# A change to a kernel

A Trainium2 kernel in Tile for eight cores. Each change is traced through the code before it is run; then its result is given, and at the end why.

## The inputs

From the reference program:

~~~python
D_MODEL = 1024
BATCH = 1
SEQ = 1024
DEPTH = 1
DEC_BATCH = 1
DEC_SEQ = 512
PAST_LEN = 128
D_S5 = D_MODEL // 2
S5_GROUP = 16
S5_GROUPS = D_S5 // S5_GROUP
S5_STATE = 64
N_DIR = 2
D_CONV = D_MODEL // 2
CONV_WIDTH = 3
N_MEM = 256
XATTN_HEADS = 4
XATTN_HEAD_DIM = D_MODEL // XATTN_HEADS
D_FF = -(-8 * D_MODEL // (3 * 256)) * 256
N_GATES = 2
D_IN = D_S5 + 3 * D_CONV + N_GATES * D_MODEL
EPS = 1e-6
DT_MIN = 1e-3
DT_MAX = 1e-1
kernel_name = "hybrid_s5_shortconv_memxattn_encoder"
~~~

The reference program's inputs, by name, type and shape, before any split over the cores:

~~~text
x_prompt: bfloat16 [1, 1024, 1024]
x_sample: bfloat16 [1, 512, 1024]
mem_prompt: bfloat16 [1, 256, 1024]
mem_sample: bfloat16 [1, 256, 1024]
norm_mix_g: bfloat16 [1, 1024]
w_in: bfloat16 [1, 1024, 4096]
b_gate: bfloat16 [1, 2048]
s5_a_re: bfloat16 [1, 2, 32, 64]
s5_a_im: bfloat16 [1, 2, 32, 64]
s5_log_dt: bfloat16 [1, 2, 32]
s5_b_re: bfloat16 [1, 2, 32, 64, 16]
s5_b_im: bfloat16 [1, 2, 32, 64, 16]
s5_c_re: bfloat16 [1, 2, 32, 16, 64]
s5_c_im: bfloat16 [1, 2, 32, 16, 64]
s5_d: bfloat16 [1, 512]
w_glu_a: bfloat16 [1, 512, 1024]
w_glu_b: bfloat16 [1, 512, 1024]
conv_w: bfloat16 [1, 3, 512]
w_conv_out: bfloat16 [1, 512, 1024]
w_o: bfloat16 [1, 1024, 1024]
norm_xattn_g: bfloat16 [1, 1024]
norm_mem_g: bfloat16 [1, 1024]
w_q: bfloat16 [1, 1024, 1024]
w_kv: bfloat16 [1, 1024, 2048]
w_xo: bfloat16 [1, 1024, 1024]
norm_ffn_g: bfloat16 [1, 1024]
w_gate_up: bfloat16 [1, 1024, 5632]
w_down: bfloat16 [1, 2816, 1024]
norm_final_g: bfloat16 [1024]
~~~

## The kernel

This version passes the check below. Parts that the changes do not touch are left out, as marked.

~~~python
import math
import ml_dtypes
import numpy as np
import concourse.bass as bass
from concourse import mybir
from concourse.libnrt import PhysicalAddress, get_dma_mask_from_physical, logical_to_physical_core_id
ALL = ("core_a", "core_b", "hbm")
F32 = mybir.dt.float32
BF16 = mybir.dt.bfloat16
FP16 = mybir.dt.float16
AF = mybir.ActivationFunctionType
ALU = mybir.AluOpType
EPS = 1e-6
GROUPS = [list(range(8))]
MAGIC = 12582912.0
TWO_PI = 6.283185
# ... lines 17 to 27 left out
def _consts():
    ident = np.eye(128, dtype=np.float32)
    eg = np.zeros((128, 4, 240), np.float32)
# ... lines 31 to 39 left out
    ones = np.ones((128, 128), np.float32)
    cb = np.concatenate([4.0 * ident, eg.reshape(128, -1), sel, ones], axis=1)
    kk = np.zeros((8, 18), np.float32)
# ... lines 43 to 47 left out
        kk[dg, 17] = 1
    kph = np.concatenate([np.arange(128), np.arange(64), np.arange(64), np.arange(128)]).astype(np.float32)
    m0 = (np.arange(128) < 64).astype(np.float32)
    cols = np.stack([m0, 1 - m0, -m0, m0 - 1, TWO_PI * (2 * m0 - 1), np.full(128, EPS)], 1)
    cf = np.concatenate([np.tile(kk.reshape(1, -1), (128, 1)), np.tile(kph[None], (128, 1)), cols], axis=1)
    hm = np.ones((8, 4), np.float32)
    hm[0, 0] = hm[0, 2] = 0
    hm[7, 1] = hm[7, 3] = 0
    return ident.astype(ml_dtypes.bfloat16), cb.astype(ml_dtypes.bfloat16), cf.astype(np.float32), hm
def kernel(tc, ins, outs):
    nc = tc.nc
    from contextlib import ExitStack
    with ExitStack() as st:
        st.enter_context(nc.allow_non_contiguous_dma(reason="small parameter loads"))
        st.enter_context(nc.allow_low_precision(reason="bf16 activations"))
        cst = st.enter_context(tc.tile_pool(name="cst", bufs=1))
        act = st.enter_context(tc.tile_pool(name="act", bufs=1))
        tmp = st.enter_context(tc.tile_pool(name="tmp", bufs=2))
        wring = st.enter_context(tc.tile_pool(name="wring", bufs=7))
        psp = st.enter_context(tc.tile_pool(name="psp", bufs=8, space=bass.MemoryType.PSUM))
        def psum(dt=F32):
            return psp.tile([128, 512] if dt == F32 else [128, 1024], dt, tag="ps", name="ps")
        rot = st.enter_context(tc.tile_pool(name="rot", bufs=5))
        class View:
            def __init__(self, ap):
                self.ap = ap
            def __getitem__(self, key):
                return self.ap[key]
        def shared(tag, shape, dt, cap):
            t = act.tile([128, cap], dt, tag=tag, name=tag)
            names = "abc"[: len(shape)]
            n = int(np.prod(shape))
            pat = f"p ({' '.join(names)}) -> p {' '.join(names)}"
            return View(t[:, 0:n].rearrange(pat, **dict(zip(names, shape))))
        def ring3(dt=BF16):
            t = rot.tile([128, 8, 192], BF16, tag="r3", name="r3")
            return t if dt == BF16 else View(t[:].bitcast(dt))
        V, S, G, P = nc.vector, nc.scalar, nc.gpsimd, nc.tensor
        pid = nc.sync.partition_id()
        idd = nc.inline_tensor(_consts()[0], name="id_const")
        cb_np, cf_np, hm_np = _consts()[1:]
        cbd = nc.inline_tensor(cb_np, name="cb_const")
        cfd = nc.inline_tensor(cf_np, name="cf_const")
        hmd = nc.inline_tensor(hm_np, name="hm_const")
        identt = cst.tile([128, 128], BF16, name="identt")
        cb = cst.tile([128, cb_np.shape[1]], BF16, name="cb")
        cf = cst.tile([128, cf_np.shape[1]], F32, name="cf")
        hm = cst.tile([4, 1], F32, name="hm")
        xt1 = act.tile([128, 1024], BF16, name="xt1")
        xt2 = act.tile([64, 1024], BF16, name="xt2")
        xt3 = act.tile([128, 1024], BF16, tag="xf0", name="xf0")
        prg = cst.tile([128, 128], BF16, name="prg")
        prm = cst.tile([128, 128], BF16, name="prm")
        ldc = cst.tile([128, 1], BF16, name="ldc")
# ... lines 102 to 104 left out
        warm = cst.tile([128, 512], BF16, name="warm")
        V.memset(warm[:], 0.0)
        nhalf = cst.tile([128, 4], F32, name="nhalf")
        ss12 = cst.tile([128, 2], F32, name="ss12")
        rr12 = cst.tile([128, 2], F32, name="rr12")
        V.memset(ss12[:], 1.0)
        V.memset(nhalf[:], -0.5)
        ur = act.tile([128, 8, 192], BF16, tag="ur", name="ur")
        ycr = act.tile([128, 8, 512], BF16, tag="ycr", name="ycr")
        U = act.tile([128, 4, 256], BF16, name="U")
        GCS = shared("gh", [8, 2, 256], BF16, 4224)
        bblk = act.tile([128, 8, 240], BF16, name="bblk")
        qT = act.tile([128, 8, 192], BF16, tag="qT", name="qT")
        w_in = ins["w_in"][0].rearrange("(k p) m -> p k m", p=128)
        def wblock(src_ap, shape, after=None):
            n = int(np.prod(shape))
            assert n <= 4096
            t = wring.tile([128, 4096], BF16, tag="w", name="w")
            if after is not None:
                V.tensor_copy(t[0:1, 0:1], after)
            v = t[:, 0:n]
            v = v.rearrange("p (a b) -> p a b", a=shape[0])
            nc.sync.dma_start(out=v, in_=src_ap)
# ... lines 128 to 198 stand in the diff
            def norm_T(xt, rows, dst, g, rr=None, mask=None, act_half=False, on_act=False):
                if rr is None:
                    ss = tmp.tile([128, 1], F32, tag="ss", name="ss")
                    square_sum(xt, rows, ss[0:rows])
                    rt = tmp.tile([128, 1], F32, tag="rr", name="rr")
                    rr = rt[0:rows, 0:1]
                    rsq(rr, ss[0:rows])
                if mask is not None:
                    V.tensor_tensor(rr[0:4], rr[0:4], mask, ALU.mult)
                dg_ = tmp.tile([128, 128], FP16, tag="dg_", name="dg_")
                if on_act:
                    S.mul(dg_[0:rows], ident[0:rows], rr)
                else:
                    V.tensor_scalar(dg_[0:rows], ident[0:rows], rr, None, ALU.mult)
                n = dst.shape[2]
                for q in range(2):
                    pt = psum()
                    for k in range(4):
                        P.matmul(pt[:, k * 128 : k * 128 + n], lhsT=xt[:, (q * 4 + k) * 128 : (q * 4 + k) * 128 + 128], rhs=dg_[0:rows, 0:n], start=True, stop=True)
                    pv = pt[:].rearrange("p (k t) -> p k t", k=4)[:, :, 0:n]
                    if g is None:
                        S.copy(dst[:, q * 4 : q * 4 + 4], pv)
                        continue
                    gs = g[:, q * 4 : q * 4 + 4]
                    if act_half and q == 1:
                        for k in range(4):
                            S.activation(dst[:, q * 4 + k], pv[:, k], AF.Copy, scale=gs[:, k : k + 1])
                    else:
                        V.tensor_tensor(dst[:, q * 4 : q * 4 + 4], pv, gs.unsqueeze(2).to_broadcast([128, 4, n]), ALU.mult)
            gcol = cst.tile([128, 5, 8], F32, name="gcol")
            pc = psum(BF16)
            P.transpose(pc[:, 0:8], prg[0:8, :], ident[0:8, 0:8])
            pw_ = psum()
            for i in range(3):
                P.matmul(pw_[:], lhsT=warm[:, 0:128], rhs=warm[:], start=True, stop=True)
            V.tensor_copy(gcol[:, 0, :], pc[:, 0:8])
# ... lines 235 to 240 stand in the diff
            usb = act.tile([128, 4, 192], BF16, name="usb")
            wu4 = w_u.rearrange("p k (c t) -> p k t c", t=4)
            for tp in range(2):
                ps = psum()
                for i in range(2):
                    t = tp * 2 + i
                    for k in range(8):
                        P.matmul(ps[:, i * 192 : i * 192 + 192], lhsT=wu4[:, k, t], rhs=xT[:, k, 0:192], start=(k == 0), stop=(k == 7))
                v = ps[:, 0:384].rearrange("p (t c) -> p t c", t=2)
                for i in range(2):
                    o = usb[:, tp * 2 + i].rearrange("p (s c) -> p c s", s=8)
                    V.tensor_copy(o[:, 0:16, :], v[:, i, 0:128].rearrange("p (c s) -> p c s", s=8))
                    V.tensor_copy(o[:, 16:24, :], v[:, i, 128:192].rearrange("p (c s) -> p c s", s=8))
            with tc.collective(replica_groups=GROUPS, shared_outs=[ur[0:64]], sems=1, stream="s5") as cc:
                inc = cc.remote_dma_broadcast_einops(
# ... lines 256 to 271 stand in the diff
            cT = act.tile([128, 2, 8, 16], F32, name="cT")
            V.tensor_copy(cT[:], pc[:, 0:256].rearrange("p (i d c) -> p i d c", i=2, d=8))
            bg, cw, dcol = pcol[:, 0:16], pcol[:, 16:28].rearrange("p (i k) -> p k i", i=3), pcol[:, 28:32]
            def small(name, n=8, dt=F32):
                return act.tile([128, n], dt, name=name)
            are, aim, ldt = s5c[:, 0:8], s5c[:, 8:16], s5c[:, 32:40]
            dt_, rho, tau, tr = small("dt_"), small("rho"), small("tau"), small("tr")
            S.activation(dt_[:], ldt, AF.Exp)
# ... lines 280 to 282 left out
            def frac(x, scratch):
                V.tensor_scalar(scratch, x, MAGIC, -MAGIC, ALU.add, ALU.add)
                V.tensor_tensor(x, x, scratch, ALU.subtract)
            frac(tau[:], tr[:])
# ... lines 287 to 289 left out
            V.tensor_tensor(EX, kk, rho[:].unsqueeze(2).to_broadcast([128, 8, 18]), ALU.mult)
            S.activation(EX, EX, AF.Exp)
            r8 = small("r8")
            S.activation(r8[:], rho[:], AF.Exp, scale=8.0)
            V.tensor_tensor(AN, kk, tau[:].unsqueeze(2).to_broadcast([128, 8, 18]), ALU.mult)
            frac(AN, tsc[:])
# ... lines 296 to 320 stand in the diff
            G.tensor_copy(D0[:], r8[:].unsqueeze(2).to_broadcast([128, 8, 192]))
            G.memset(D0[:, :, 0:1], 0.0)
            G.memset(D0[:, 0:4, 128:129], 0.0)
            G.memset(D0[:, 4:8, 64:65], 0.0)
            nr, den, fr, fi, q1, al, be, nal = (small(f"s_{i}") for i in range(8))
            c17, s17 = CS[:, :, 17], SN[:, :, 17]
            V.tensor_scalar(nr[:], c17, -1.0, None, ALU.add)
            V.tensor_tensor(den[:], are, are, ALU.mult)
            V.tensor_tensor(q1[:], aim, aim, ALU.mult)
            V.tensor_tensor(den[:], den[:], q1[:], ALU.add)
# ... lines 331 to 354 left out
            WST = act.tile([128, 8, 8, 16], BF16, name="WST")
            scb = act.tile([128, 8192], FP16, tag="kva", name="kva")
            scf = scb[:].bitcast(F32)
            w4a, w4b = (scf[:, i * 1152 : i * 1152 + 1024].rearrange("p (a b c) -> p a b c", a=8, b=8) for i in range(2))
            def bc_k(x, n):
                return x.unsqueeze(3).to_broadcast([128, 8, n, 16])
            def bc_p(x, n):
                return x.unsqueeze(2).to_broadcast([128, 8, n, 16])
# ... lines 363 to 370 stand in the diff
            V.scalar_tensor_tensor(UV[:, 0], C0, M0, UV[:, 4], ALU.mult, ALU.add)
            V.tensor_scalar(UV[:, 4], C0, NM1, None, ALU.mult)
            V.scalar_tensor_tensor(UV[:, 1], S0, NM0, UV[:, 4], ALU.mult, ALU.add)
            V.tensor_scalar(UV[:, 4], S0, NM0, None, ALU.mult)
# ... lines 375 to 388 stand in the diff
            def gates(blk, m0, tps=(0, 1)):
                for tp in tps:
                    ps = psum()
                    for i in range(2):
                        mm(ps[:, i * 192 : i * 192 + 192], blk, tp * 2 + i, xT[:, :, 0:192])
                    for i in range(2):
# ... lines 395 to 462 stand in the diff
                P.transpose(pw[:, dg * 128 : dg * 128 + 128], WST[:, dg].rearrange("p s c -> p (s c)"), ident)
# ... lines 464 to 470 stand in the diff
                for g in range(4):
                    dg = d * 4 + g
                    ps = psum()
                    for i in range(2):
                        lh = WS[:, dg, i * 64 : i * 64 + 128]
                        rhs = U[:, g, 0:192] if d == 0 else U[:, g, 191::-1]
                        P.matmul(ps[:, i * 192 : i * 192 + 192], lhsT=lh, rhs=rhs, start=True, stop=True)
                    ab = tmp.tile([128, 2, 192], BF16, tag="ab", name="ab")
                    V.tensor_tensor(ab[:], ps[:, 0:384].rearrange("p (i c) -> p i c", i=2), CSI[:, dg], ALU.mult)
                    V.tensor_tensor(srot[:, dg], ab[:, 0], ab[:, 1], ALU.add)
            for d in range(2):
                V.tensor_tensor_scan(
                    gst[:, d * 4 : d * 4 + 4].rearrange("p g c -> p (g c)"),
                    D0[:, d * 4 : d * 4 + 4].rearrange("p g c -> p (g c)"),
                    srot[:, d * 4 : d * 4 + 4].rearrange("p g c -> p (g c)"),
                    0.0, ALU.mult, ALU.add,
                )
                for g in range(4):
# ... lines 489 to 495 stand in the diff
                for i in (1, 2):
# ... lines 497 to 502 stand in the diff
                n = 0
                for s in range(8):
                    cf_ = CA[:, g].rearrange("p k c -> p (k c)")
                    P.matmul(
                        pm[:, g * 128 + s * 16 : g * 128 + 128], lhsT=bblk[:, g, (7 - s) * 16 : (7 - s) * 16 + 128], rhs=cf_[:, 0 : (8 - s) * 16],
# ... lines 508 to 510 left out
                for s in range(8):
                    cb_ = CA[:, 4 + g].rearrange("p k c -> p (k c)")
                    P.matmul(
                        pm[:, g * 128 : g * 128 + (s + 1) * 16], lhsT=bblk[:, 4 + g, (7 - s) * 16 : (7 - s) * 16 + 128], rhs=cb_[:, (8 - s) * 16 : 144],
                        start=False, stop=(s == 7), skip_group_check=True,
                    )
# ... lines 517 to 535 stand in the diff
                for g in range(4):
                    o = ps[:, g * 128 : g * 128 + 128]
                    P.matmul(o, lhsT=U[:, g, b * 128 : b * 128 + 128], rhs=Mi[:, g], start=True, stop=False)
                    for i, tab in ((0, CA), (1, CB)):
                        P.matmul(o, lhsT=GCS[:, g, i, b * 128 : b * 128 + 128], rhs=tab[:, g, 1:9].rearrange("p k c -> p (k c)"), start=False, stop=False)
                    for i, tab in ((0, CA), (1, CB)):
                        lh = GCS[:, 4 + g, i, b * 128 : b * 128 + 128]
                        P.matmul(o, lhsT=lh, rhs=tab[:, 4 + g, 0:8].rearrange("p k c -> p (k c)"), start=False, stop=(i == 1))
                y = act.tile([128, 512], BF16, name=nm)
                n = 128 if b == 0 else 64
                S.activation(
                    y[0:n].rearrange("q (g p s) -> q g s p", s=8, g=4),
                    ps[0:n].rearrange("q (g s p) -> q g s p", g=4, s=8),
                    AF.Gelu_apprx_tanh,
                )
                yout.append(y)
            with tc.collective(replica_groups=GROUPS, shared_outs=[ycr[:]], sems=1, stream="s5") as cc:
# ... lines 553 to 583 stand in the diff
                ps = psum()
                for fi_ in range(2):
                    ft = fp * 2 + fi_
                    for s in range(8):
                        P.matmul(
                            ps[:, fi_ * 192 + s * 24 : fi_ * 192 + s * 24 + 24],
                            lhsT=ycv[:, ft * 128 : ft * 128 + 128, s], rhs=sel24, start=True, stop=True,
                        )
                v = ps[:, 0:384].rearrange("p (f s c) -> p f c s", f=2, s=8)
                for o, c0, c1 in ((0, 0, 16), (128, 16, 24)):
                    n = (c1 - c0) * 8
# ... lines 595 to 600 stand in the diff
            pss = {}
            def steps(ps, tile, a, b):
                lo, hi, ops = tile
                for q in range(a, min(b, len(ops))):
                    w = ops[q][1].shape[-1]
                    o0 = ops[q][2] if len(ops[q]) > 2 else 0
                    P.matmul(ps[:, lo + o0 : lo + o0 + w], lhsT=ops[q][0], rhs=ops[q][1], start=(q == 0), stop=(q == len(ops) - 1), skip_group_check=True)
# ... lines 608 to 631 left out
        def dense(ws, rhs, m):
            blk, c = ws[m // 4], (m % 4) * 128
            return [(blk[:, k, c : c + 128], rhs[:, k]) for k in range(8)]
        def two(ps, n=192):
            return ps[:, 0 : 2 * n].rearrange("p (t c) -> p t c", t=2)
        with tc.manual_schedule(engines=ET_PE):
            wga = wblock(ins["w_glu_a"][0].rearrange("(k p) m -> p k m", p=128), (4, 1024))
            wgb = wblock(ins["w_glu_b"][0].rearrange("(k p) m -> p k m", p=128), (4, 1024))
            mg = ring3(FP16)
            def glu_evac(m):
                def f(ps):
# ... lines 643 to 645 left out
                    V.scalar_tensor_tensor(t1[:], tb[:], 1.0, ps[:, 0:192], ALU.add, ALU.mult)
                    V.scalar_tensor_tensor(t1[:], tg[:, m], 1.0, t1[:], ALU.add, ALU.mult)
                    V.tensor_tensor(mg[:, m], t1[:], cg[:, m], ALU.add)
                return f
            run(
                [
                    (
                        [(lo, lo + 192, [(w_[:, k, m * 128 : m * 128 + 128], yT[:, k]) for k in range(4)]) for lo, w_ in ((192, wgb), (0, wga))],
                        glu_evac(m),
                    )
                    for m in range(8)
# ... lines 657 to 663 stand in the diff
            sq = ring3()
            def wo_tile(i, m):
                ops = dense(wo, mg, m)
                ops.append((xt1[:, m * 128 : m * 128 + 128], ident4))
                ops.append((xt2[:, m * 128 : m * 128 + 128], ident4[0:64, 0:64], 128))
                return (i * 192, i * 192 + 192, ops[0:1] + ops[8:] + ops[1:8])
            def wo_evac(tp):
                def f(ps):
                    v = two(ps)
                    sl = slice(tp * 2, tp * 2 + 2)
                    V.tensor_tensor(hg[:, sl], v, gq[:, sl].unsqueeze(2).to_broadcast([128, 2, 192]), ALU.mult)
# ... lines 675 to 694 left out
            def scores(h):
# ... lines 696 to 707 left out
                for b in range(2):
                    S.activation(
                        pb_[:, b], sc[:, b * 256 : b * 256 + 256], AF.Exp,
                        bias=mx[:, b : b + 1], scale=ra[:, b : b + 1], accum_out=sm[:, b : b + 1],
# ... lines 712 to 806 left out
            for q in range(11):
                t = wring.tile([128, 4096], BF16, tag="w", name="w")
                blk = t[:].rearrange("p (k two m) -> p k two m", k=8, two=2)
# ... lines 810 to 830 left out
        def to_rank0(fo, n, gas, stream):
            bufs = [g_ for g_, _ in gas]
            with tc.collective(replica_groups=GROUPS, shared_outs=bufs, sems=1, stream=stream) as cc:
                for arm in tc.SwitchCoreId([mybir.EngineType.Pool], n=256):
# ... lines 835 to 837 left out
                    if rank == 0:
                        cc.wait_entry_barrier(synchronizes=bufs)
                        inc = sum(bin(get_dma_mask_from_physical(core(k), core(0))).count("1") for k in range(1, 8))
                        cc.wait_inc(cc.sems[0], inc * len(gas), acquire=bufs)
                    else:
                        to = PhysicalAddress.from_phys(core(0), node_id=arm.node_id_4)
                        for g_, sl in gas:
                            cc.remote_dma(
                                g_[:, rank, :], fo[0:n, sl], remote_sem=cc.sems[0], pid=to.pnc, routing_id=to.rid,
                                dma_engine_mask=get_dma_mask_from_physical(core(rank), core(0)),
                            )
        gb0 = act.tile([128, 8192], FP16, tag="kva", name="kva")
        gb1 = act.tile([128, 8, 512], BF16, tag="ycr", name="ycr")
# ... lines 851 to 922 left out
        with tc.manual_schedule(engines=ET_PE):
            finish(2)
        send(2)
~~~

## The check

Each version is built for the chip and then run in the instruction-level simulator with its race detector on. The run must end, and the outputs must be finite and agree with the reference within bounds. A version can fail by a data race, a semaphore race, a deadlock, NaN or inf, wrong values, a read of memory that it has not written, or a refusal by the build. The simulator fills memory that was never written with NaN and refuses most reads of bytes that still belong to an earlier tile. Tile gives a tile its slot at its first write; tiles of one tag take their slots in the order in which the code first writes them, while other ready work may be reordered; a deadlock over slots is found when the kernel is built. The race detector takes semaphore waits and drains, with what follows from them, as order. Queue order serves between TensorE's matmuls and transposes, except in the row-tile case below; on another engine it does not order a compute instruction's write after an earlier compute instruction's read, whatever the distance. It also counts as data races, when nothing orders them, two engines on one PSUM bank and 32-partition quadrant, reads included; two matmuls from different row tiles of one tiling mode into one bank and quadrant; and two Pool instructions in which different Q7 cores both read or both write the same 16 partitions, the cores being counted from each operand's start partition. A wait on an engine's compute instruction covers its earlier compute instructions. Most reads of SBUF or PSUM bytes last written under another tensor's name are refused, padding included.

## Change 1, to the kernel above

~~~diff
--- before.py
+++ after.py
@@ -128,71 +128,70 @@
             return v
         brw = cst.tile([128, 2, 8, 16], BF16, name="brw")
         crw = cst.tile([128, 2, 2, 64], BF16, name="crw")
-        for i, nm in enumerate(["s5_a_re", "s5_a_im"]):
-            nc.scalar.dma_start(
-                out=prm[i * 8 : i * 8 + 8, :].rearrange("r (h n) -> r h n", h=2),
-                in_=ins[nm][0].rearrange("d g n -> (d g) n").unsqueeze(1).to_broadcast([8, 2, 64]),
-            )
-        G.dma_start(out=ldc[32:40, :], in_=ins["s5_log_dt"][0].rearrange("d (g o) -> (d g) o", o=1))
-        G.dma_start(out=prm[40:56, :], in_=ins["b_gate"][0].rearrange("(k p) -> k p", p=128))
-        G.dma_start(out=prm[56:68, :], in_=ins["conv_w"][0].rearrange("i (k p) -> (i k) p", p=128))
-        G.dma_start(
-            out=prm[68:72, :].rearrange("g (s p) -> g s p", s=8),
-            in_=ins["s5_d"][0].rearrange("(g p) -> g p", p=16).unsqueeze(1).to_broadcast([4, 8, 16]),
-        )
-        for i, nm in enumerate(["s5_c_re", "s5_c_im"]):
-            G.dma_start(
-                out=crw[:, i],
-                in_=ins[nm][0].rearrange("d g p n -> (d g p) n").unsqueeze(1).to_broadcast([128, 2, 64]),
-            )
+        E = mybir.EngineType
+        def rsq(out, ss, n=1024):
+            V.tensor_scalar(out, ss, 1.0 / n, EPS, ALU.mult, ALU.add)
+            G.tensor_tensor(out, out, nhalf[0 : out.shape[0], 0 : out.shape[1]], ALU.pow)
         xp, xs = ins["x_prompt"][0], ins["x_sample"][0]
         nc.sync.dma_start(out=xt1[:], in_=xp[bass.ds(pid * 128, 128), :])
         nc.sync.dma_start(out=xt2[:], in_=xs[bass.ds(pid * 64, 64), :])
-        sq1 = tmp.tile([128, 1024], BF16, tag="sqj", name="sqj", bufs=1)
-        S.activation(sq1[:], xt1[:], AF.Square, accum_out=ss12[:, 0:1])
-        V.scalar_tensor_tensor(U[0:64].rearrange("p a b -> p (a b)"), xt2[:], 1.0, xt2[:], ALU.mult, ALU.mult, accum_out=ss12[0:64, 1:2])
-        V.tensor_scalar(rr12[:], ss12[:], 1.0 / 1024, EPS, ALU.mult, ALU.add)
-        G.tensor_tensor(rr12[:], rr12[:], nhalf[:, 0:2], ALU.pow)
-        for i, nm in enumerate(["s5_b_re", "s5_b_im"]):
-            for h in range(2):
-                G.dma_start(out=brw[h * 64 : h * 64 + 64, i], in_=ins[nm][0].rearrange("d g n p -> n (d g) p"))
-        for i, nm in enumerate(["norm_xattn_g", "norm_mem_g", "norm_ffn_g", "norm_final_g"]):
-            src = ins[nm] if nm == "norm_final_g" else ins[nm][0]
-            G.dma_start(out=prg[8 + i * 8 : 16 + i * 8, :], in_=src.rearrange("(k p) -> k p", p=128))
-        nc.scalar.dma_start(out=identt[:], in_=idd[:, :])
-        nc.scalar.dma_start(out=prg[0:8, :], in_=ins["norm_mix_g"][0].rearrange("(k p) -> k p", p=128))
+        for i, (src, row) in enumerate([(xp, (pid * 128 + 1023) % 1024), (xp, (pid * 128 + 128) % 1024), (xs, (pid * 64 + 511) % 512), (xs, (pid * 64 + 64) % 512)]):
+            nc.sync.dma_start(out=xt3[i : i + 1, :], in_=src[bass.ds(row, 1), :])
+        nc.sync.dma_start(out=hm[:], in_=hmd[bass.ds(pid, 1), :].rearrange("a p -> p a"))
         wub = wring.tile([128, 4096], BF16, tag="w", name="w")
         w_u = wub[:].rearrange("p (a b) -> p a b", a=8)
         for i in range(2):
             nc.sync.dma_start(out=w_u[:, i * 4 : i * 4 + 4], in_=w_in[:, i * 4 : i * 4 + 4, 0:512])
         nc.sync.dma_start(out=cf[:], in_=cfd[:, :])
-        nc.sync.dma_start(out=xt3[0:1, :], in_=xp[bass.ds((pid * 128 + 1023) % 1024, 1), :])
-        nc.sync.dma_start(out=xt3[1:2, :], in_=xp[bass.ds((pid * 128 + 128) % 1024, 1), :])
-        nc.sync.dma_start(out=xt3[2:3, :], in_=xs[bass.ds((pid * 64 + 511) % 512, 1), :])
-        nc.sync.dma_start(out=xt3[3:4, :], in_=xs[bass.ds((pid * 64 + 64) % 512, 1), :])
-        nc.sync.dma_start(out=hm[:], in_=hmd[bass.ds(pid, 1), :].rearrange("a p -> p a"))
-        G.memset(ur[64:128].bitcast(F32), 0.0)
-        G.memset(ycr[:].bitcast(F32), 0.0)
-        G.memset(U[:, :, 192:256], 0.0)
-        G.memset(GCS[:, :, :, 192:256], 0.0)
-        G.memset(GCS[:, 0:4, :, 0:1], 0.0)
-        G.memset(GCS[:, 4:8, :, 191:192], 0.0)
-        G.memset(bblk[:].bitcast(F32), 0.0)
-        w_g2 = [wblock(w_in[:, :, 3072:3584], (8, 512))]
-        w_g2.append(wblock(w_in[:, :, 3584:4096], (8, 512)))
-        ident, ident4 = identt[:], cb[:, 0:128]
-        eg = cb[:, 128:1088].rearrange("q (g c) -> q g c", g=4)
-        sel24, ones = cb[:, 1088:1112], cb[:, 1112:1240]
-        kk = cf[:, 0:144].rearrange("q (d k) -> q d k", d=8)
-        kph = cf[:, 144:528].rearrange("q (d c) -> q d c", d=2)
-        M0, M1, NM0, NM1, SG2PI, EPSC = (cf[:, 528 + i : 529 + i] for i in range(6))
-        with tc.manual_schedule(engines={mybir.EngineType.PE}):
+        w_gc = wblock(w_in[:, :, 1536:2048], (8, 512))
+        w_xc = wblock(w_in[:, :, 512:1024], (8, 512))
+        nc.sync.dma_start(out=cb[:], in_=cbd[:, :])
+        with tc.manual_schedule(engines={E.PE, E.Pool, E.Activation}):
+            nc.scalar.dma_start(out=identt[:], in_=idd[:, :])
+            nc.scalar.dma_start(out=prg[0:8, :], in_=ins["norm_mix_g"][0].rearrange("(k p) -> k p", p=128))
+            for i, nm in enumerate(["s5_a_re", "s5_a_im"]):
+                nc.scalar.dma_start(
+                    out=prm[i * 8 : i * 8 + 8, :].rearrange("r (h n) -> r h n", h=2),
+                    in_=ins[nm][0].rearrange("d g n -> (d g) n").unsqueeze(1).to_broadcast([8, 2, 64]),
+                )
+            G.dma_start(out=ldc[32:40, :], in_=ins["s5_log_dt"][0].rearrange("d (g o) -> (d g) o", o=1))
+            G.dma_start(out=prm[40:56, :], in_=ins["b_gate"][0].rearrange("(k p) -> k p", p=128))
+            G.dma_start(out=prm[56:68, :], in_=ins["conv_w"][0].rearrange("i (k p) -> (i k) p", p=128))
+            G.dma_start(
+                out=prm[68:72, :].rearrange("g (s p) -> g s p", s=8),
+                in_=ins["s5_d"][0].rearrange("(g p) -> g p", p=16).unsqueeze(1).to_broadcast([4, 8, 16]),
+            )
+            G.memset(ur[64:128].bitcast(F32), 0.0)
+            sq1 = tmp.tile([128, 1024], BF16, tag="sqj", name="sqj", bufs=1)
+            ss3 = cst.tile([128, 1], F32, name="ss3")
+            rr3 = cst.tile([128, 1], F32, name="rr3")
+            S.activation(warm[:, 3:4], nhalf[:, 0:1], AF.Square)
+            S.activation(sq1[:], xt1[:], AF.Square, accum_out=ss12[:, 0:1])
+            V.scalar_tensor_tensor(U[0:64].rearrange("p a b -> p (a b)"), xt2[:], 1.0, xt2[:], ALU.mult, ALU.mult, accum_out=ss12[0:64, 1:2])
+            rsq(rr12[:], ss12[:])
+            sq3_ = tmp.tile([128, 1024], BF16, tag="sqj", name="sqj", bufs=1)
+            S.activation(sq3_[:], xt3[:], AF.Square, accum_out=ss3[:])
+            for i, nm in enumerate(["s5_c_re", "s5_c_im"]):
+                G.dma_start(
+                    out=crw[:, i],
+                    in_=ins[nm][0].rearrange("d g p n -> (d g p) n").unsqueeze(1).to_broadcast([128, 2, 64]),
+                )
+            rsq(rr3[:], ss3[:])
+            for i, nm in enumerate(["s5_b_re", "s5_b_im"]):
+                for h in range(2):
+                    G.dma_start(out=brw[h * 64 : h * 64 + 64, i], in_=ins[nm][0].rearrange("d g n p -> n (d g) p"))
+            for i, nm in enumerate(["norm_xattn_g", "norm_mem_g", "norm_ffn_g", "norm_final_g"]):
+                src = ins[nm] if nm == "norm_final_g" else ins[nm][0]
+                G.dma_start(out=prg[8 + i * 8 : 16 + i * 8, :], in_=src.rearrange("(k p) -> k p", p=128))
+            ident, ident4 = identt[:], cb[:, 0:128]
+            eg = cb[:, 128:1088].rearrange("q (g c) -> q g c", g=4)
+            sel24, ones = cb[:, 1088:1112], cb[:, 1112:1240]
+            kk = cf[:, 0:144].rearrange("q (d k) -> q d k", d=8)
+            kph = cf[:, 144:528].rearrange("q (d c) -> q d c", d=2)
+            M0, M1, NM0, NM1, SG2PI, EPSC = (cf[:, 528 + i : 529 + i] for i in range(6))
             pw_ = psum()
-            for i in range(12):
+            for i in range(11):
                 P.matmul(pw_[:], lhsT=warm[:, 0:128], rhs=warm[:], start=True, stop=True)
-            def rsq(out, ss, n=1024):
-                V.tensor_scalar(out, ss, 1.0 / n, EPS, ALU.mult, ALU.add)
-                G.tensor_tensor(out, out, nhalf[0 : out.shape[0], 0 : out.shape[1]], ALU.pow)
             def square_sum(xt, rows, ss):
                 sqj = tmp.tile([128, 1024], BF16, tag="sqj", name="sqj", bufs=1)
                 S.activation(sqj[0:rows], xt, AF.Square, accum_out=ss)
@@ -235,6 +234,13 @@
             xT = act.tile([128, 8, 196], FP16, name="xT")
             norm_T(xt1[:], 128, xT[:, :, 0:128], gcol[:, 0, :], rr=rr12[:, 0:1], act_half=True)
             norm_T(xt2[:], 64, xT[:, :, 128:192], gcol[:, 0, :], rr=rr12[0:64, 1:2], act_half=True)
+            V.tensor_copy(prm[32:40, :], ldc[32:40, 0:1].to_broadcast([8, 128]))
+            s5c = cst.tile([128, 40], F32, name="s5c")
+            pcol = cst.tile([128, 32], F32, name="pcol")
+            pc = psum(BF16)
+            P.transpose(pc[:, 0:128], prm[:], ident)
+            V.tensor_copy(s5c[:], pc[:, 0:40])
+            V.tensor_copy(pcol[:], pc[:, 40:72])
             def mm(ps_ap, blk, m, rhs, kts=8):
                 for k in range(kts):
                     P.matmul(ps_ap, lhsT=blk[:, k, m * 128 : m * 128 + 128], rhs=rhs[:, k, :], start=(k == 0), stop=(k == kts - 1))
@@ -256,16 +262,12 @@
                     ur[0:64], usb[:], remote_sem=cc.sems[0], rearrange="R (S p) t c -> S (t p) R c"
                 )
                 cc.wait_inc(cc.sems[0], inc, acquire=[ur[0:64]])
-            norm_T(xt3[:], 128, xT[:, :, 192:196], gcol[:, 0, :], mask=hm[:])
-            V.tensor_copy(prm[32:40, :], ldc[32:40, 0:1].to_broadcast([8, 128]))
-            s5c = cst.tile([128, 40], F32, name="s5c")
-            pc = psum(BF16)
-            P.transpose(pc[:, 0:64], prm[0:64, :], ident[0:64, 0:64])
-            V.tensor_copy(s5c[:], pc[:, 0:40])
-            pcol = cst.tile([128, 32], F32, name="pcol")
-            pc = psum(BF16)
-            P.transpose(pc[:, 0:128], prm[:], ident)
-            V.tensor_copy(pcol[:], pc[:, 40:72])
+            norm_T(xt3[:], 128, xT[:, :, 192:196], gcol[:, 0, :], rr=rr3[:], mask=hm[:])
+            w_gb = wblock(w_in[:, :, 1024:1536], (8, 512), after=usb[0:1, 3, 191:192])
+            w_g2 = [wblock(w_in[:, :, 3072:3584], (8, 512))]
+            w_g2.append(wblock(w_in[:, :, 3584:4096], (8, 512)))
+            w_g0a = wblock(w_in[:, :, 2048:2560], (8, 512))
+            w_g0b = wblock(w_in[:, :, 2560:3072], (8, 512))
             pc = psum(BF16)
             for i in range(2):
                 P.transpose(pc[:, i * 128 : i * 128 + 128], crw[:, i].rearrange("p a n -> p (a n)"), ident)
@@ -296,25 +298,11 @@
             tau8 = small("tau8")
             V.tensor_scalar(tau8[:], tau[:], 8.0, None, ALU.mult)
             frac(tau8[:], tr[:])
-            PA = shared("sc1", [8, 192], F32, 1536)
-            PB = shared("sc0", [8, 192], F32, 1536)
-            for d in range(2):
-                V.tensor_tensor(
-                    PA[:, d * 4 : d * 4 + 4], kph[:, d].unsqueeze(1).to_broadcast([128, 4, 192]),
-                    tau8[:, d * 4 : d * 4 + 4].unsqueeze(2).to_broadcast([128, 4, 192]), ALU.mult,
-                )
-            frac(PA[:], PB[:])
             S.activation(SN, AN, AF.Sin, scale=TWO_PI)
             S.activation(CS, AN, AF.Sin, scale=TWO_PI / 2)
             CSI = act.tile([128, 8, 2, 192], BF16, name="CSI")
-            S.activation(PB[:], PA[:], AF.Sin, scale=TWO_PI / 2)
-            S.activation(CSI[:, :, 1, :], PA[:], AF.Sin, scale=SG2PI)
-            S.activation(PB[:], PB[:], AF.Square)
             S.activation(CS, CS, AF.Square)
             V.tensor_scalar(CS, CS, -2.0, 1.0, ALU.mult, ALU.add)
-            V.tensor_scalar(CSI[:, :, 0, :], PB[:], -2.0, 1.0, ALU.mult, ALU.add)
-            V.memset(CSI[:, 0:4, :, 127:128], 0.0)
-            V.memset(CSI[:, 4:8, :, 63:64], 0.0)
             V.tensor_tensor(CS, CS, EX, ALU.mult)
             V.tensor_tensor(SN, SN, EX, ALU.mult)
             D0 = act.tile([128, 8, 192], F32, name="D0")
@@ -363,8 +351,6 @@
             V.tensor_tensor(w4a[:], bc_k(X, 8), bc_p(brw[:, 0], 8), ALU.mult)
             V.tensor_tensor(w4b[:], bc_k(Y, 8), bc_p(brw[:, 1], 8), ALU.mult)
             V.tensor_tensor(WST[:], w4a[:], w4b[:], ALU.add)
-            G.tensor_copy(bblk[:, 0:4, 112:128], WST[:, 0:4, 7, :])
-            G.tensor_copy(bblk[:, 4:8, 112:128], WST[:, 4:8, 0, :])
             C0, S0 = CS[:, :, 0:9], SN[:, :, 0:9]
             UV = act.tile([128, 5, 8, 9], F32, name="UV")
             V.tensor_scalar(UV[:, 4], S0, NM1, None, ALU.mult)
@@ -375,14 +361,68 @@
             V.scalar_tensor_tensor(UV[:, 2], C0, M1, UV[:, 4], ALU.mult, ALU.add)
             V.tensor_scalar(UV[:, 4], S0, NM1, None, ALU.mult)
             V.scalar_tensor_tensor(UV[:, 3], C0, NM0, UV[:, 4], ALU.mult, ALU.add)
+            PA = shared("sc1", [8, 192], F32, 1536)
+            PB = shared("sc0", [8, 192], F32, 1536)
+            for d in range(2):
+                V.tensor_tensor(
+                    PA[:, d * 4 : d * 4 + 4], kph[:, d].unsqueeze(1).to_broadcast([128, 4, 192]),
+                    tau8[:, d * 4 : d * 4 + 4].unsqueeze(2).to_broadcast([128, 4, 192]), ALU.mult,
+                )
+            frac(PA[:], PB[:])
             CA = act.tile([128, 8, 9, 16], BF16, name="CA")
             CB = act.tile([128, 8, 9, 16], BF16, name="CB")
             c4a = scf[:, 2304:3456].rearrange("p (a b c) -> p a b c", a=8, b=9)
-            c4b = scf[:, 0:1152].rearrange("p (a b c) -> p a b c", a=8, b=9)
-            for dst, iu, iv in ((CA, 0, 1), (CB, 2, 3)):
+            c4b = ycr[:].rearrange("p a b -> p (a b)").bitcast(F32)[:, 0:1152].rearrange("p (a b c) -> p a b c", a=8, b=9)
+            def ctable(dst, iu, iv):
                 G.tensor_tensor(c4a[:], bc_k(UV[:, iu], 9), bc_p(cT[:, 0], 9), ALU.mult)
                 G.tensor_tensor(c4b[:], bc_k(UV[:, iv], 9), bc_p(cT[:, 1], 9), ALU.mult)
                 G.tensor_tensor(dst[:], c4a[:], c4b[:], ALU.add)
+            gcs = act.tile([128, 4, 196], FP16, tag="zc", name="zc")
+            xcs = act.tile([128, 4, 196], FP16, name="xcs")
+            for blk, dst in ((w_gc, gcs), (w_xc, xcs)):
+                for tp in range(2):
+                    pg = psum()
+                    for i in range(2):
+                        mm(pg[:, i * 196 : i * 196 + 196], blk, tp * 2 + i, xT)
+                    S.copy(dst[:, tp * 2 : tp * 2 + 2], pg[:, 0:392].rearrange("p (t c) -> p t c", t=2))
+            z = act.tile([128, 4, 196], FP16, name="z")
+            for o, i0, n in ((1, 0, 128), (131, 128, 64)):
+                G.tensor_tensor(z[:, :, o : o + n], xcs[:, :, i0 : i0 + n], gcs[:, :, i0 : i0 + n], ALU.mult)
+            for j, o in enumerate((0, 129, 130, 195)):
+                G.tensor_tensor(z[:, :, o : o + 1], xcs[:, :, 192 + j : 193 + j], gcs[:, :, 192 + j : 193 + j], ALU.mult)
+            cw2 = act.tile([128, 4, 3], F32, name="cw2")
+            V.tensor_scalar(cw2[:], cw, 2.0, None, ALU.mult)
+            ctable(CA, 0, 1)
+            S.activation(PB[:], PA[:], AF.Sin, scale=TWO_PI / 2)
+            S.activation(CSI[:, :, 1, :], PA[:], AF.Sin, scale=SG2PI)
+            S.activation(PB[:], PB[:], AF.Square)
+            V.tensor_scalar(CSI[:, :, 0, :], PB[:], -2.0, 1.0, ALU.mult, ALU.add)
+            V.memset(CSI[:, 0:4, :, 127:128], 0.0)
+            V.memset(CSI[:, 4:8, :, 63:64], 0.0)
+            cvin = act.tile([128, 4, 192], FP16, name="cvin")
+            gbs = act.tile([128, 4, 192], FP16, name="gbs")
+            for tp in range(2):
+                pb = psum()
+                for i in range(2):
+                    mm(pb[:, i * 192 : i * 192 + 192], w_gb, tp * 2 + i, xT[:, :, 0:192])
+                S.copy(gbs[:, tp * 2 : tp * 2 + 2], pb[:, 0:384].rearrange("p (t c) -> p t c", t=2))
+            G.memset(U[:, :, 192:256], 0.0)
+            for g in range(4):
+                ps = psum()
+                for s in range(8):
+                    P.matmul(
+                        ps[:, 0:192].rearrange("p (r c) -> p r c", r=8), lhsT=eg[:, g, (7 - s) * 16 : (7 - s) * 16 + 128],
+                        rhs=ur[:, :, s * 24 : s * 24 + 24], start=(s == 0), stop=(s == 7),
+                    )
+                v = ps[:, 0:192].rearrange("p (r c) -> p r c", r=8)
+                S.copy(U[:, g, 0:128].rearrange("p (r c) -> p r c", r=8), v[:, :, 0:16])
+                S.copy(U[:, g, 128:192].rearrange("p (r c) -> p r c", r=8), v[:, :, 16:24])
+            G.memset(GCS[:, :, :, 192:256], 0.0)
+            G.memset(GCS[:, 0:4, :, 0:1], 0.0)
+            G.memset(GCS[:, 4:8, :, 191:192], 0.0)
+            G.memset(bblk[:].bitcast(F32), 0.0)
+            G.tensor_copy(bblk[:, 0:4, 112:128], WST[:, 0:4, 7, :])
+            G.tensor_copy(bblk[:, 4:8, 112:128], WST[:, 4:8, 0, :])
             hbg = act.tile([128, 16], F32, name="hbg")
             V.tensor_scalar(hbg[:], bg, 0.5, None, ALU.mult)
             tg = act.tile([128, 16, 192], FP16, name="tg")
@@ -395,68 +435,6 @@
                         m = m0 + tp * 2 + i
                         S.activation(tg[:, m], ps[:, i * 192 : i * 192 + 192], AF.Tanh, bias=hbg[:, m : m + 1], scale=0.5)
             gates(w_g2[0], 8)
-            gates(w_g2[1], 12)
-            w_gc = wblock(w_in[:, :, 1536:2048], (8, 512))
-            w_xc = wblock(w_in[:, :, 512:1024], (8, 512), after=usb[0:1, 3, 191:192])
-            nc.sync.dma_start(out=cb[:], in_=cbd[:, :])
-            w_gb = wblock(w_in[:, :, 1024:1536], (8, 512))
-            pgs = [psum(), psum()]
-            for tp in range(2):
-                pg = pgs[tp]
-                for i in range(2):
-                    mm(pg[:, i * 196 : i * 196 + 196], w_gc, tp * 2 + i, xT)
-            z = act.tile([128, 4, 196], FP16, name="z")
-            for tp in range(2):
-                px, pg = psum(), pgs[tp]
-                for i in range(2):
-                    mm(px[:, i * 196 : i * 196 + 196], w_xc, tp * 2 + i, xT)
-                xc = tmp.tile([128, 2, 196], FP16, tag="xc", name="xc")
-                S.copy(xc[:], px[:, 0:392].rearrange("p (t c) -> p t c", t=2))
-                pgv = pg[:, 0:392].rearrange("p (t c) -> p t c", t=2)
-                zz = z[:, tp * 2 : tp * 2 + 2]
-                for o, i0, n in ((1, 0, 128), (131, 128, 64)):
-                    V.tensor_tensor(zz[:, :, o : o + n], xc[:, :, i0 : i0 + n], pgv[:, :, i0 : i0 + n], ALU.mult)
-                zh = zz[:, :, 0:1]
-                for j, o in enumerate((0, 129, 130, 195)):
-                    V.tensor_tensor(zz[:, :, o : o + 1], xc[:, :, 192 + j : 193 + j], pgv[:, :, 192 + j : 193 + j], ALU.mult)
-            cw2 = act.tile([128, 4, 3], F32, name="cw2")
-            V.tensor_scalar(cw2[:], cw, 2.0, None, ALU.mult)
-            cvin = act.tile([128, 4, 192], FP16, name="cvin")
-            gbs = act.tile([128, 4, 192], FP16, name="gbs")
-            for tp in range(2):
-                pb = psum()
-                for i in range(2):
-                    mm(pb[:, i * 192 : i * 192 + 192], w_gb, tp * 2 + i, xT[:, :, 0:192])
-                S.copy(gbs[:, tp * 2 : tp * 2 + 2], pb[:, 0:384].rearrange("p (t c) -> p t c", t=2))
-            pc = psum(BF16)
-            P.transpose(pc[:, 0:128], prg[:], ident)
-            V.tensor_copy(gcol[:, 1:5, :], pc[:, 8:40].rearrange("p (i k) -> p i k", i=4))
-            gq = act.tile([128, 8], F32, name="gq")
-            V.tensor_scalar(gq[:], gcol[:, 1, :], 0.25, None, ALU.mult)
-            w_g0a = wblock(w_in[:, :, 2048:2560], (8, 512))
-            w_g0b = wblock(w_in[:, :, 2560:3072], (8, 512))
-            mtb = wring.tile([128, 4096], BF16, tag="w", name="w")
-            mtv = mtb[:].rearrange("p (i f) -> p i f", i=4)
-            for i in range(2):
-                nc.sync.dma_start(
-                    out=mtv[:, i * 2 : i * 2 + 2, :], in_=ins["mem_prompt" if i == 0 else "mem_sample"][0].rearrange("(i p) f -> p i f", p=128)
-                )
-            mt = [mtv[:, i] for i in range(4)]
-            wkvb = wring.tile([128, 4096], BF16, tag="w", name="w")
-            wkv = wkvb[:, 0:2048].rearrange("p (k two m) -> p k two m", k=8, two=2)
-            w_kv = ins["w_kv"][0].rearrange("(k p) m -> p k m", p=128)
-            nc.sync.dma_start(out=wkv[:, :, 0, :], in_=w_kv[:, :, bass.ds(pid * 128, 128)])
-            nc.sync.dma_start(out=wkv[:, :, 1, :], in_=w_kv[:, :, bass.ds(pid * 128 + 1024, 128)])
-            for g in range(4):
-                ps = psum()
-                for s in range(8):
-                    P.matmul(
-                        ps[:, 0:192].rearrange("p (r c) -> p r c", r=8), lhsT=eg[:, g, (7 - s) * 16 : (7 - s) * 16 + 128],
-                        rhs=ur[:, :, s * 24 : s * 24 + 24], start=(s == 0), stop=(s == 7),
-                    )
-                v = ps[:, 0:192].rearrange("p (r c) -> p r c", r=8)
-                S.copy(U[:, g, 0:128].rearrange("p (r c) -> p r c", r=8), v[:, :, 0:16])
-                S.copy(U[:, g, 128:192].rearrange("p (r c) -> p r c", r=8), v[:, :, 16:24])
             WS = act.tile([128, 8, 192], BF16, name="WS")
             pw = psum(BF16)
             for dg in range(8):
@@ -464,7 +442,14 @@
             pwv = pw[:].rearrange("p (d c) -> p d c", d=8)
             S.copy(WS[:, :, 0:128], pwv)
             V.tensor_copy(WS[:, :, 128:192], pwv[:, :, 0:64])
-            gates(w_g0a, 0, (0,))
+            gates(w_g2[1], 12)
+            ctable(CB, 2, 3)
+            G.memset(ycr[:].bitcast(F32), 0.0)
+            pc = psum(BF16)
+            P.transpose(pc[:, 0:128], prg[:], ident)
+            V.tensor_copy(gcol[:, 1:5, :], pc[:, 8:40].rearrange("p (i k) -> p i k", i=4))
+            gq = act.tile([128, 8], F32, name="gq")
+            V.tensor_scalar(gq[:], gcol[:, 1, :], 0.25, None, ALU.mult)
             srot = ring3()
             gst = ring3()
             for d in range(2):
@@ -489,7 +474,6 @@
                     dg = d * 4 + g
                     o = GCS[:, dg, :, 1:192] if d == 0 else GCS[:, dg, :, 190::-1]
                     V.tensor_tensor(o, gst[:, dg, 0:191].unsqueeze(1).to_broadcast([128, 2, 191]), CSI[:, dg, :, 0:191], ALU.mult)
-            gates(w_g0a, 0, (1,))
             zc = act.tile([128, 4, 194], FP16, name="zc")
             for k in range(4):
                 V.tensor_scalar(zc[:, k], z[:, k, 0:194], cw2[:, k, 0:1], None, ALU.mult)
@@ -497,6 +481,29 @@
                     V.scalar_tensor_tensor(zc[:, k], z[:, k, i : i + 194], cw2[:, k, i : i + 1], zc[:, k], ALU.mult, ALU.add)
             V.tensor_tensor(cvin[:, :, 0:128], zc[:, :, 0:128], gbs[:, :, 0:128], ALU.mult)
             V.tensor_tensor(cvin[:, :, 128:192], zc[:, :, 130:194], gbs[:, :, 128:192], ALU.mult)
+            mtb = wring.tile([128, 4096], BF16, tag="w", name="w")
+            mtv = mtb[:].rearrange("p (i f) -> p i f", i=4)
+            for i in range(2):
+                nc.sync.dma_start(
+                    out=mtv[:, i * 2 : i * 2 + 2, :], in_=ins["mem_prompt" if i == 0 else "mem_sample"][0].rearrange("(i p) f -> p i f", p=128)
+                )
+            mt = [mtv[:, i] for i in range(4)]
+            wkvb = wring.tile([128, 4096], BF16, tag="w", name="w")
+            wkv = wkvb[:, 0:2048].rearrange("p (k two m) -> p k two m", k=8, two=2)
+            w_kv = ins["w_kv"][0].rearrange("(k p) m -> p k m", p=128)
+            nc.sync.dma_start(out=wkv[:, :, 0, :], in_=w_kv[:, :, bass.ds(pid * 128, 128)])
+            nc.sync.dma_start(out=wkv[:, :, 1, :], in_=w_kv[:, :, bass.ds(pid * 128 + 1024, 128)])
+            w_cv = wblock(ins["w_conv_out"][0].rearrange("(k p) m -> p k m", p=128), (4, 1024))
+            gates(w_g0a, 0)
+            mss = cst.tile([128, 4], F32, name="mss")
+            mrr = cst.tile([128, 4], F32, name="mrr")
+            for i in range(4):
+                square_sum(mt[i], 128, mss[:, i : i + 1])
+            S.activation(mrr[:], mss[:], AF.Identity, bias=EPSC, scale=1.0 / 1024)
+            G.tensor_tensor(mrr[:], mrr[:], nhalf[:], ALU.pow)
+            wkvh = wkvb[:, 2048:4096].bitcast(FP16).rearrange("p (k m) -> p k m", k=8)
+            G.tensor_tensor(wkvh, wkvb[:, 0:2048].rearrange("p (k m) -> p k m", k=8), gcol[:, 2, :].unsqueeze(2).to_broadcast([128, 8, 256]), ALU.mult)
+            wkv = wkvh.rearrange("p k (two m) -> p k two m", two=2)
             Mi = act.tile([128, 4, 128], BF16, name="Mi")
             pm = psum()
             for g in range(4):
@@ -517,19 +524,16 @@
             for g in range(4):
                 V.scalar_tensor_tensor(Mi[:, g], ident, dcol[:, g : g + 1], pm[:, g * 128 : g * 128 + 128], ALU.mult, ALU.add)
             gates(w_g0b, 4)
-            S.activation(warm[:, 1:2], nhalf[:, 0:1], AF.Gelu_apprx_tanh)
-            mss = cst.tile([128, 4], F32, name="mss")
-            mrr = cst.tile([128, 4], F32, name="mrr")
-            for i in range(4):
-                square_sum(mt[i], 128, mss[:, i : i + 1])
-            rsq(mrr[:], mss[:])
-            wkvh = wkvb[:, 2048:4096].bitcast(FP16).rearrange("p (k m) -> p k m", k=8)
-            G.tensor_tensor(wkvh, wkvb[:, 0:2048].rearrange("p (k m) -> p k m", k=8), gcol[:, 2, :].unsqueeze(2).to_broadcast([128, 8, 256]), ALU.mult)
-            wkv = wkvh.rearrange("p k (two m) -> p k two m", two=2)
-            mTb = wring.tile([128, 4096], BF16, tag="w", name="w")
-            mT = mTb[:].bitcast(FP16).rearrange("p (k t) -> p k t", k=8)
-            for i in range(4):
-                norm_T(mt[i], 128, mT[:, :, i * 128 : i * 128 + 128], None, rr=mrr[:, i : i + 1], on_act=True)
+            S.activation(warm[:, 1:2], tg[:, 7, 0:1], AF.Gelu_apprx_tanh)
+            cg = ring3(FP16)
+            for tp in range(4):
+                ps = psum()
+                for i in range(2):
+                    mm(ps[:, i * 192 : i * 192 + 192], w_cv, tp * 2 + i, cvin, kts=4)
+                V.scalar_tensor_tensor(
+                    cg[:, tp * 2 : tp * 2 + 2], tg[:, 8 + tp * 2 : 10 + tp * 2], 1.0,
+                    ps[:, 0:384].rearrange("p (t c) -> p t c", t=2), ALU.add, ALU.mult,
+                )
             yout = []
             for b, nm in ((0, "yp"), (1, "ys")):
                 ps = psum()
@@ -553,31 +557,10 @@
                 i1 = cc.remote_dma_broadcast_einops(ycr[0:16], yout[0][:], remote_sem=cc.sems[0], rearrange="R (S c) e -> S c R e")
                 i2 = cc.remote_dma_broadcast_einops(ycr[32:40], yout[1][0:64], remote_sem=cc.sems[0], rearrange="R (S c) e -> S c R e")
                 cc.wait_inc(cc.sems[0], i1 + i2, acquire=[ycr[:]])
-            kvlb = act.tile([128, 1024], BF16, tag="xf1", name="xf1")
-            kvl = View(kvlb[:].bitcast(FP16))
-            ps = psum()
-            for k in range(8):
-                P.matmul(ps[:], lhsT=wkv[:, k, 0, :], rhs=mT[:, k, :], start=(k == 0), stop=(k == 7))
-            S.copy(kvl[:, 0:512], ps[:])
-            ps = psum()
+            mTb = wring.tile([128, 4096], BF16, tag="w", name="w")
+            mT = mTb[:].bitcast(FP16).rearrange("p (k t) -> p k t", k=8)
             for i in range(4):
-                for k in range(8):
-                    P.matmul(ps[:, i * 128 : i * 128 + 128], lhsT=mT[:, k, i * 128 : i * 128 + 128], rhs=wkv[:, k, 1, :], start=(k == 0), stop=(k == 7))
-            S.copy(kvl[:, 512:1024], ps[:])
-            kva = shared("kva", [8, 1024], FP16, 8192)
-            with tc.collective(replica_groups=GROUPS, shared_outs=[kva[:]], sems=1, stream="kv") as cc:
-                inc = cc.remote_dma_broadcast_einops(kva[:], kvl[:], remote_sem=cc.sems[0], repeat="R p c -> S p R c")
-                cc.wait_inc(cc.sems[0], inc, acquire=[kva[:]])
-            w_cv = wblock(ins["w_conv_out"][0].rearrange("(k p) m -> p k m", p=128), (4, 1024))
-            cg = ring3(FP16)
-            for tp in range(4):
-                ps = psum()
-                for i in range(2):
-                    mm(ps[:, i * 192 : i * 192 + 192], w_cv, tp * 2 + i, cvin, kts=4)
-                V.scalar_tensor_tensor(
-                    cg[:, tp * 2 : tp * 2 + 2], tg[:, 8 + tp * 2 : 10 + tp * 2], 1.0,
-                    ps[:, 0:384].rearrange("p (t c) -> p t c", t=2), ALU.add, ALU.mult,
-                )
+                norm_T(mt[i], 128, mT[:, :, i * 128 : i * 128 + 128], None, rr=mrr[:, i : i + 1], on_act=True)
             yT = act.tile([128, 4, 192], BF16, name="yT")
             ycv = ycr[:].rearrange("q R (e s) -> q (R e) s", s=8)
             for fp in range(2):
@@ -595,6 +578,21 @@
                     V.tensor_copy(
                         yT[:, fp * 2 : fp * 2 + 2, o : o + n].rearrange("p f (c s) -> p f c s", s=8), v[:, :, c0:c1, :]
                     )
+            kvlb = act.tile([128, 1024], BF16, tag="xf1", name="xf1")
+            kvl = View(kvlb[:].bitcast(FP16))
+            ps = psum()
+            for k in range(8):
+                P.matmul(ps[:], lhsT=wkv[:, k, 0, :], rhs=mT[:, k, :], start=(k == 0), stop=(k == 7))
+            S.copy(kvl[:, 0:512], ps[:])
+            ps = psum()
+            for i in range(4):
+                for k in range(8):
+                    P.matmul(ps[:, i * 128 : i * 128 + 128], lhsT=mT[:, k, i * 128 : i * 128 + 128], rhs=wkv[:, k, 1, :], start=(k == 0), stop=(k == 7))
+            S.copy(kvl[:, 512:1024], ps[:])
+            kva = shared("kva", [8, 1024], FP16, 8192)
+            with tc.collective(replica_groups=GROUPS, shared_outs=[kva[:]], sems=1, stream="kv") as cc:
+                inc = cc.remote_dma_broadcast_einops(kva[:], kvl[:], remote_sem=cc.sems[0], repeat="R p c -> S p R c")
+                cc.wait_inc(cc.sems[0], inc, acquire=[kva[:]])
         ET_PE = {mybir.EngineType.PE}
         def run(banks, split, ahead=4, hooks=()):
             hooks = dict(hooks)
@@ -657,7 +655,7 @@
                 ],
                 (2,),
             )
-            S.activation(warm[:, 0:1], nhalf[:, 0:1], AF.Exp)
+            S.activation(warm[:, 0:1], mg[:, 7, 0:1], AF.Exp)
             wo = w1024("w_o")
             h1 = shared("sc0", [8, 192], F32, 1536)
             hg = ring3()
~~~

### Trace

Step 1. The diff, hunk by hunk.
- Hunk 1: small loads regrouped. `rsq` moves up, halo rows load in a loop, and `w_gc`, `w_xc`, `cb` load early. `manual_schedule` gains Pool and Activation. New `ss3`, `rr3`; warm matmuls 12 to 11.
- Hunk 2: one `prm` transpose now feeds `s5c` and `pcol`.
- Hunk 3: halo `norm_T` takes `rr3`; five wring loads move here.
- Hunks 4, 5, 6: PA/PB/CSI move later; bblk copies move; `c4b` moves from `scf` to `ycr`; `ctable`; `gcs` (tag zc), `xcs`, `z` on Pool; memsets and the U build move.
- Hunks 7 to 9: gate order, `ctable(CB)`, the `ycr` memset, `mtb`/`wkvb`/`w_cv`, `mss`/`mrr`, `wkvh` earlier.
- Hunks 10 to 13: `cg` earlier; `mT`, `kvl` and the kv collective later; warm activations get data inputs.

Step 2. Is the halo statistic written before use? `S.activation(sq3_[:], xt3[:], AF.Square, accum_out=ss3[:])` covers 128 rows while the DMAs fill rows 0 to 3. The passing code squared all 128 through `norm_T(xt3[:], 128, ...)` and used all rows as `lhsT`. The filler of rows 4 to 127 can only be in lines left out (102 to 104), and no printed line moves relative to them. `rsq(rr3[:], ss3[:])` uses `nhalf[0:128, 0:1]`, memset to -0.5. A zero row gives 1e-6 to the power -0.5, which is 1000, finite in FP16. `dg_[0:rows, 0:4]` holds the diagonal only on rows 0 to 3, so the other rows contribute zero. The mask `V.tensor_tensor(rr[0:4], rr[0:4], mask, ...)` gets [4,1] operands and runs before the scaling, as a tracked dependency.

Step 3. `sq1` and `sq3_` share tag sqj with one slot. Both are written by ACT and never read, so the second takes the slot after the first.

Step 4. The prm transpose: `P.transpose(pc[:, 0:128], prm[:], ident)` puts rows 0 to 39 in columns 0 to 39 and rows 40 to 71 in columns 40 to 71. `s5c` takes 0:40 and `pcol` takes 40:72, the same columns as before. `V.tensor_copy(prm[32:40, :], ldc...)` precedes it. The columns carry correct data.

Step 5. wring with 7 slots, in first-write order: wub 1, w_gc 2, w_xc 3, w_gb 4, w_g2[0] 5, w_g2[1] 6, w_g0a 7. The eighth, w_g0b, needs wub's slot; wub is last read by the `usb` matmuls, earlier in the text. The ninth, mtb, needs w_gc, done with the `gcs` matmuls. wkvb takes w_xc's, w_cv takes w_gb's after the `gbs` matmuls, and mTb takes w_g2[0]'s after `gates(w_g2[0], 8)`. `wga` and `wgb` take w_g2[1]'s and w_g0a's. Every release stands earlier in program order than the claim, so no cycle arises here.

Does `after=usb[0:1, 3, 191:192]` on w_gb stall its own release chain? It waits for `usb`, made from wub and xT alone. The later loads wait behind that first write, and nothing `usb` needs waits on them.

Step 6. Can three in-order engines block each other? PE, Pool and ACT now each follow the text, and a wait for data or a slot among them runs from a later line to an earlier one, provided no reader precedes its writer in the text and every slot's release stands earlier than its claim. Checks: `ctable(CA, 0, 1)` reads UV and cT, both above. The Sin on PA follows `frac(PA[:], PB[:])`. `wkvh` reads `gcol[:, 2, :]`, copied in hunk 7 above it. `S.activation(warm[:, 1:2], tg[:, 7, 0:1], ...)` follows `gates(w_g0b, 4)`, whose tp=1, i=1 writes m = 4+3 = 7. The PSUM tag's first writes are all PE's, in textual order, and each tile that is read is evacuated before eight more are claimed. How the collectives sit inside a manual Pool block is not printed; the send precedes `wait_inc` on every core in all three cases, so a blocked Pool has already sent.

Step 7. `c4b` on `ycr`: 8*512 bf16 is 8192 bytes, or 2048 F32; 1152 are used, split 8 by 9 by 16 = 1152. Writes and reads go by `ycr`'s own name. `ctable(CA)` and `ctable(CB)` are its only users, then `G.memset(ycr[:].bitcast(F32), 0.0)` clears all of it. Could the memset overtake the add that reads `c4b`? Queue order alone would not serve for a write after a read on Pool. These are tracked accesses of one tile, so a semaphore wait is generated, and every operand starts at partition 0, giving equal Q7 shares.
Could a peer's broadcast land before the memset? `shared_outs=[ycr[:]]` declares the buffer to the collective, after the memset in the text. The signalling inside the helper is not printed, but nothing local writes `ycr` between the memset and the acquire. `c4a` at `scf[2304:3456]` avoids the w4 regions (0 to 2176), and `kva` claims that tag only after `ctable(CB)`.

Step 8. `z` on Pool: operands `xcs`, `gcs` are SBUF FP16, legal where PSUM would not be. Columns written: 1 to 128, 131 to 194, then 0, 129, 130, 195, which is all 196. Halo inputs 192 to 195 come from `mm(..., xT)`, whose columns 192:196 were filled by the halo `norm_T` above; 392 fp32 fit one bank. `gcs` carries tag zc; the later `zc` tile takes that slot once the Pool products are finished, and its writes depend on `z` anyway. All 194 columns of each k are written before being read.

Step 9. U, GCS and bblk. The early V scratch on `U[0:64]` is followed by `G.memset(U[:, :, 192:256], 0.0)` and the S copies to 0:192, so block b=1 (128:256) is whole. GCS: V writes 1:192 for d=0 and 190 down to 0 for d=1, memsets supply columns 0 and 191 and 192:256, and these stand above the V writes. bblk is memset, then 112:128 copied, then used by `pm`. `G.memset(ur[64:128]...)` stays above the `ur` matmuls.

Step 10. CSI now follows UV. PB is scratch for `frac`, then Sin, Square, and `CSI[:, :, 0, :]`; the first CSI reader is in the `srot` loop. EX, CS and SN do not depend on PA. `SG2PI` and cf are loaded.

Step 11. `S.activation(mrr[:], mss[:], AF.Identity, bias=EPSC, scale=1.0 / 1024)`: EPSC is column 533, sixth in `cols`, equal to EPS. The pow with `nhalf[:]` [128,4] matches in shape. The result equals the old `rsq`.

Step 12. Ring and space. The r3 order srot, gst, cg, mg, hg fits 5 slots. `xcs` adds 1568 bytes, while the removed `xc` pair freed 2*784 = 1568. `zc` grows 16 bytes and ss3, rr3 are tiny, so space is near neutral. `S.activation(warm[:, 3:4], ...)` writes 0.25 into a memset tile whose products are never read.

Step 13. Weighing. No printed line yields a fault. The riskiest new access is `c4b` inside the shared `ycr`, closed by the full `G.memset(ycr...)` before the collective that names `ycr[:]`. What remains is the behaviour of a manual Pool queue around the collectives, which is not shown. The forecast is that the version will pass.

Verdict before the run: it passes the check (chance of passing: 80 in 100).

### Result

The version produced NaN or inf.

~~~text
concourse.bass_interp.WorkerFailure: Worker process crashed during simulation: 1 (exit code 1), 2 (exit code 1), 3 (exit code 1), 4 (exit code 1), 5 (exit code 1), 6 (exit code 1), 7 (exit code 1), 8 (exit code 1)
Worker 1 raised bass_rust.NonfiniteError: dt.float16@r3_1191_set+1344:[[1536, 128], [1, 1]]_acted has 8 nonfinite elements, 6.25%
(The other workers' errors are in this exception's `raised`, and on stderr.)
~~~

## Trying a fix

The message names an FP16 `r3` tile, row 1536 = 8*192, one column per partition at 1344 = 7*192. That is `mg[:, 7, 0:1]`, and `_acted` points to the ScalarE operation. The only printed instruction with this operand is `S.activation(warm[:, 0:1], mg[:, 7, 0:1], AF.Exp)`, which the change set off: before, Exp read `nhalf`, -0.5. `mg` is an unnormalised sum carried at four times its value, as `ident4` shows, so Exp likely overflows in 8 of 128 partitions (8/128 = 6.25%); fp32 Exp does so above about 88.7. The repair must bound the argument yet keep the read of `mg`, which places this table warm-up after the gated sum. A small scale does both. The sibling Gelu reads `tg[:, 7, 0:1]`, a Tanh output within 1, and needs nothing.

~~~diff
--- before.py
+++ after.py
@@ -656,5 +656,5 @@
                 (2,),
             )
-            S.activation(warm[:, 0:1], mg[:, 7, 0:1], AF.Exp)
+            S.activation(warm[:, 0:1], mg[:, 7, 0:1], AF.Exp, scale=1e-6)
             wo = w1024("w_o")
             h1 = shared("sc0", [8, 192], F32, 1536)
~~~

A finite FP16 input is at most 65504 in size, so the scaled argument stays within 0.066 and Exp stays near 1. The dependency on `mg`, the engine and the output column are unchanged, and no space or semaphore is added. The remaining risk is that `mg` itself is nonfinite, or that a later fault, hidden by the early stop, shows in the collectives or the attention. The numbers fit an overflow better, so a pass is likely. Chance of passing: 85 in 100.

The patched version passed the check.

The run confirms that the bounded argument removes the refusal and that no second fault stood behind it in the check; the patched version was not run on a chip. The patch removes the overflow and gives up nothing of the change, since the read of `mg` stays. It mends no output: on the printed lines nothing uses the value of this Exp, so what changes is only that the check is quiet. The size of `mg` was never printed. The factor four rests on `ident4` and on the 0.25 in `gq`, because lines 643 to 645 are left out. No other printed place needs mending.

## Why change 1 failed

The rule that decides, that a nonfinite activation result is refused even where nothing uses it, comes from the message. The function is applied to `scale * in + bias` (the Trainium skill, ScalarE page), so the scale acts before Exp. Until the change, the argument was the constant -0.5 from `nhalf`.

A positive infinity or a NaN in the column read would have stayed nonfinite through the small scale, so the pass supports neither being there.

Only the checker objects: on a chip the overflow would land in `warm[:, 0:1]`, whose printed readers are the earlier warm-up matmuls, and no printed line carries it to an output.

The trace in hindsight. No step visited the last hunk. Step 1 reduced it to "warm activations get data inputs" and stopped its list at hunk 13, though the diff has 14. Step 6 then tested only the order of the Gelu on `tg[:, 7, 0:1]`, and step 12 only `warm[:, 3:4]`. Step 13's "No printed line yields a fault" is therefore false, since the Exp line of the last hunk yields it, and `c4b` in `ycr` was not the riskiest new access.

The range of the new Exp argument was never examined. `mg` is `V.tensor_tensor(mg[:, m], t1[:], cg[:, m], ALU.add)`: `t1` is a projection times `tg[:, m] + 1`, which is at most 2, and `tb[:] + 1`, whose `tb` is not printed, and `cg` is a convolution projection from doubled weights `cw2`. Nothing printed bounds that below the overflow. The exact magnitude depends on the inputs, but the printed lines already show that the argument is no longer a constant.

Step 6 also placed the `gcol[:, 1:5, :]` copy in hunk 7; it is in hunk 8. Step 1 put `mtb`, `wkvb`, `w_cv`, `mss`, `mrr` and `wkvh` in hunks 7 to 9; they are added in hunk 10. Those slips do not affect the order shown. Step 6's "a blocked Pool has already sent" took `cc.wait_inc` for a wait that can hold Pool, and step 13 kept a doubt about the Pool queue around the collectives. As called here it executes nothing and holds no engine: this core's later accesses to the buffers in `acquire=` wait for the count.

To carry over. When a dummy activation that read a constant is pointed at live data to fix its place in the order, check the range of that data against the function, Exp above all: the check inspects the result even if nothing reads it.
